# A change to a kernel

A Trainium2 kernel in Tile. Each change is traced through the code before it is run; then its result is given, and at the end why.

## The reference

~~~python
import numpy as np
def setup_inputs():
    B, S, H = (8, 2048, 2560)
    return {'scores': np.random.randn(B, S, S).astype(np.float32), 'values': np.random.randn(B, S, H).astype(np.float32)}
def reference(scores, values):
    best_j = np.argmax(scores, axis=2)
    B, S, H = values.shape
    b_idx = np.arange(B)[:, None]
    gathered = values[b_idx, best_j, :].copy()
    out = np.zeros_like(values)
    np.add.at(out, (b_idx, best_j, slice(None)), gathered)
    return out.astype(np.float32)
import numpy as _np_drawn
_drawn = setup_inputs
def setup_inputs():
    _np_drawn.random.seed(108825833)
    return _drawn()
~~~

## The kernel

This version passes the check below.

~~~python
import copy
from contextlib import ExitStack
import concourse.bass as bass
import concourse.tile as tile
from concourse import bass_utils, mybir
from concourse._compat import with_exitstack
FP32 = mybir.dt.float32
BF16 = mybir.dt.bfloat16
INT32 = mybir.dt.int32
U32 = mybir.dt.uint32
ALU = mybir.AluOpType
P = 128
def copy_rows(nc, out, in_, idx, bound):
    eng = nc.gpsimd
    n, h = out.shape
    src = eng.lower_ap_dma(in_, for_indirect_dma=True)
    dst = eng.lower_ap_dma(out, for_indirect_dma=True)
    ind = eng.lower_ap_dma(idx, for_indirect_dma=True)
    src = copy.replace(src[0], dynamic_ap_info=mybir.DynamicAccessPatternInfo(
        actual_ap=[[h, n], [1, h]], indirect_dim_max_index=in_.shape[0],
        offset_expr=[mybir.DynamicAccessPatternOffsetExpr(
            aff_expr=mybir.DynamicAccessPatternOffsetExprAffExpr(arg_id=1, kind="IndirectArgId"), coef=h)]))
    ins = mybir.InstDMACopy(name=nc.get_next_instruction_name(), engine=mybir.EngineType.Pool, queue="qPoolDynamic",
                            mode="Copy", oob_is_err=False, ins=[src, ind[0], mybir.RegisterAccess(regref=bound.name, dtype=mybir.dt.int32)], outs=[dst[0]])
    return eng.add_instruction(ins)
@with_exitstack
def kernel_body(
    ctx: ExitStack,
    tc: tile.TileContext,
    scores: bass.AP,
    values: bass.AP,
    out: bass.AP,
):
    nc = tc.nc
    B, S, S2 = scores.shape
    _, _, H = values.shape
    assert S == S2
    NT = S // P
    last_row = nc.gpsimd.to_reg(B * S - 1)
    BIG = float(1 << 24)
    values_flat = values.rearrange("b s h -> (b s) h")
    out_flat = out.rearrange("b s h -> (b s) h")
    consts = ctx.enter_context(tc.tile_pool(name="consts", bufs=1))
    spool = ctx.enter_context(tc.tile_pool(name="spool", bufs=7))
    small = ctx.enter_context(tc.tile_pool(name="small", bufs=4))
    idxp = ctx.enter_context(tc.tile_pool(name="idxp", bufs=2))
    psum_c = ctx.enter_context(tc.tile_pool(name="psum_c", bufs=2, space=bass.MemoryType.PSUM))
    iota_i = consts.tile([P, NT], INT32)
    nc.gpsimd.iota(iota_i[:], pattern=[[P, NT]], base=0, channel_multiplier=1)
    row_f = consts.tile([P, NT], FP32)
    nc.vector.tensor_copy(row_f[:], iota_i[:])
    lane_i = consts.tile([P, P], INT32)
    nc.gpsimd.iota(lane_i[:], pattern=[[1, P]], base=0, channel_multiplier=0)
    lane_f = consts.tile([P, P], FP32)
    nc.vector.tensor_copy(lane_f[:], lane_i[:])
    zrow = consts.tile([P, H], FP32)
    nc.vector.memset(zrow[:], 0.0)
    NB = 8
    vbig = consts.tile([P, NB * H], FP32)
    nc.gpsimd.memset(vbig[:], 0.0)
    vslot = 0
    for b in range(B):
        cnt_ps = psum_c.tile([P, NT], FP32)
        for t in range(NT):
            s_tile = spool.tile([P, S], FP32)
            nc.sync.dma_start(out=s_tile[:], in_=scores[b, t * P:(t + 1) * P, :])
            mx = small.tile([P, 8], FP32)
            nc.vector.max(out=mx[:], in_=s_tile[:])
            am = small.tile([P, 8], U32)
            nc.vector.max_index(out=am[:], in_max=mx[:], in_values=s_tile[:])
            lo = small.tile([P, 1], U32)
            nc.vector.tensor_single_scalar(out=lo[:], in_=am[:, 0:1], scalar=P - 1, op=ALU.bitwise_and)
            hi = small.tile([P, 1], U32)
            nc.vector.tensor_single_scalar(out=hi[:], in_=am[:, 0:1], scalar=7, op=ALU.logical_shift_right)
            oh_lo = small.tile([P, P], BF16)
            nc.vector.tensor_scalar(out=oh_lo[:], in0=lane_f[:], scalar1=lo[:, 0:1], scalar2=None, op0=ALU.is_equal)
            oh_hi = small.tile([P, NT], BF16)
            nc.vector.tensor_scalar(out=oh_hi[:], in0=lane_f[:, 0:NT], scalar1=hi[:, 0:1], scalar2=None, op0=ALU.is_equal)
            nc.tensor.matmul(out=cnt_ps[:], lhsT=oh_lo[:], rhs=oh_hi[:], start=(t == 0), stop=(t == NT - 1))
        cnt = idxp.tile([P, NT], FP32)
        nc.vector.tensor_copy(cnt[:], cnt_ps[:])
        def row_list(name, op, c):
            big = idxp.tile([P, NT], FP32, name=name + "_big")
            nc.vector.tensor_scalar(out=big[:], in0=cnt[:], scalar1=c, scalar2=BIG, op0=op, op1=ALU.mult)
            rf = idxp.tile([P, NT], FP32, name=name + "_f")
            nc.vector.scalar_tensor_tensor(out=rf[:], in0=big[:], scalar=float(b * S), in1=row_f[:], op0=ALU.add, op1=ALU.add)
            ri = idxp.tile([P, NT], INT32, name=name + "_i")
            nc.vector.tensor_copy(ri[:], rf[:])
            return ri
        one_i = row_list("one", ALU.not_equal, 1.0)
        zero_i = row_list("zero", ALU.is_gt, 0.0)
        many_i = row_list("many", ALU.is_lt, 2.0)
        for t in range(NT):
            v_tile = vbig[:, vslot * H:(vslot + 1) * H]
            vslot = (vslot + 1) % NB
            nc.gpsimd.indirect_dma_start(
                out=v_tile, out_offset=None, in_=values_flat[:, :],
                in_offset=bass.IndirectOffsetOnAxis(ap=many_i[:, t:t + 1], axis=0),
                bounds_check=B * S - 1, oob_is_err=False)
            copy_rows(nc, out[b, t * P:(t + 1) * P, :], values_flat[:, :], one_i[:, t:t + 1], last_row)
            nc.gpsimd.indirect_dma_start(
                out=out_flat[:, :], out_offset=bass.IndirectOffsetOnAxis(ap=zero_i[:, t:t + 1], axis=0),
                in_=zrow[:], in_offset=None,
                bounds_check=B * S - 1, oob_is_err=False)
            nc.scalar.activation(out=v_tile, in_=v_tile, func=mybir.ActivationFunctionType.Copy, bias=0.0, scale=cnt[:, t:t + 1])
            nc.gpsimd.indirect_dma_start(
                out=out_flat[:, :], out_offset=bass.IndirectOffsetOnAxis(ap=many_i[:, t:t + 1], axis=0),
                in_=v_tile, in_offset=None,
                bounds_check=B * S - 1, oob_is_err=False)
_INS = ['scores', 'values']
_OUTS = [((8, 2048, 2560), 'float32')]
def kernel(**inputs):
    import numpy as _np
    import concourse.bacc as _bacc
    import concourse.tile as _tile
    from concourse import mybir as _mybir
    from concourse.bass_utils import run_bass_kernel_spmd as _run
    nc = _bacc.Bacc("TRN2", target_bir_lowering=False, num_devices=1)
    arrays, args = {}, []
    for name in _INS:
        a = _np.ascontiguousarray(inputs[name])
        if a.dtype.kind in "iu":
            a = a.astype(_np.int64)
        arrays[f"in_{name}_dram"] = a
        args.append(nc.dram_tensor(f"in_{name}_dram", a.shape, _mybir.dt.from_np(a.dtype), kind="ExternalInput").ap())
    for i, (shape, dtype) in enumerate(_OUTS):
        dt = _mybir.dt.from_np(_np.dtype(dtype))
        args.append(nc.dram_tensor(f"out_{i}_dram", shape, dt, kind="ExternalOutput").ap())
    with _tile.TileContext(nc) as tc:
        kernel_body(tc, *args)
    r = _run(nc, [arrays], core_ids=[0])
    got = tuple(r.results[0][f"out_{i}_dram"] for i in range(len(_OUTS)))
    return got[0]
~~~

## The check

Each version is built for the chip and then run in the instruction-level simulator with its race detector on. The run must end, and the outputs must be finite and agree with the reference within bounds. A version can fail by a data race, a semaphore race, a deadlock, NaN or inf, wrong values, a read of memory that it has not written, or a refusal by the build. The simulator fills memory that was never written with NaN and refuses most reads of bytes that still belong to an earlier tile. Tile gives a tile its slot at its first write; tiles of one tag take their slots in the order in which the code first writes them, while other ready work may be reordered; a deadlock over slots is found when the kernel is built.

## Change 1, to the kernel above

~~~diff
--- before.py
+++ after.py
@@ -12,16 +12,16 @@
 P = 128
 def copy_rows(nc, out, in_, idx, bound):
     eng = nc.gpsimd
-    n, h = out.shape
-    src = eng.lower_ap_dma(in_, for_indirect_dma=True)
-    dst = eng.lower_ap_dma(out, for_indirect_dma=True)
+    n, h = in_.shape
+    src = eng.lower_ap_dma(in_, for_indirect_dma=True)[0]
+    dst = eng.lower_ap_dma(out, for_indirect_dma=True)[0]
     ind = eng.lower_ap_dma(idx, for_indirect_dma=True)
-    src = copy.replace(src[0], dynamic_ap_info=mybir.DynamicAccessPatternInfo(
-        actual_ap=[[h, n], [1, h]], indirect_dim_max_index=in_.shape[0],
+    dst = copy.replace(dst, dynamic_ap_info=mybir.DynamicAccessPatternInfo(
+        actual_ap=[[h, n], [1, h]], indirect_dim_max_index=out.shape[0],
         offset_expr=[mybir.DynamicAccessPatternOffsetExpr(
             aff_expr=mybir.DynamicAccessPatternOffsetExprAffExpr(arg_id=1, kind="IndirectArgId"), coef=h)]))
     ins = mybir.InstDMACopy(name=nc.get_next_instruction_name(), engine=mybir.EngineType.Pool, queue="qPoolDynamic",
-                            mode="Copy", oob_is_err=False, ins=[src, ind[0], mybir.RegisterAccess(regref=bound.name, dtype=mybir.dt.int32)], outs=[dst[0]])
+                            mode="Copy", oob_is_err=False, ins=[src, ind[0], mybir.RegisterAccess(regref=bound.name, dtype=mybir.dt.int32)], outs=[dst])
     return eng.add_instruction(ins)
 @with_exitstack
 def kernel_body(
@@ -53,11 +53,14 @@
     nc.gpsimd.iota(lane_i[:], pattern=[[1, P]], base=0, channel_multiplier=0)
     lane_f = consts.tile([P, P], FP32)
     nc.vector.tensor_copy(lane_f[:], lane_i[:])
-    zrow = consts.tile([P, H], FP32)
+    zrow = consts.tile([P, H], BF16)
     nc.vector.memset(zrow[:], 0.0)
     NB = 8
     vbig = consts.tile([P, NB * H], FP32)
     nc.gpsimd.memset(vbig[:], 0.0)
+    def writes_out(ins):
+        tc.declare_no_dep(ins.ins, group="out", reason="disjoint rows")
+        tc.add_to_no_dep_group("out", ins.ins)
     vslot = 0
     for b in range(B):
         cnt_ps = psum_c.tile([P, NT], FP32)
@@ -97,16 +100,16 @@
                 out=v_tile, out_offset=None, in_=values_flat[:, :],
                 in_offset=bass.IndirectOffsetOnAxis(ap=many_i[:, t:t + 1], axis=0),
                 bounds_check=B * S - 1, oob_is_err=False)
-            copy_rows(nc, out[b, t * P:(t + 1) * P, :], values_flat[:, :], one_i[:, t:t + 1], last_row)
-            nc.gpsimd.indirect_dma_start(
+            writes_out(copy_rows(nc, out_flat[:, :], values[b, t * P:(t + 1) * P, :], one_i[:, t:t + 1], last_row))
+            writes_out(nc.gpsimd.indirect_dma_start(
                 out=out_flat[:, :], out_offset=bass.IndirectOffsetOnAxis(ap=zero_i[:, t:t + 1], axis=0),
                 in_=zrow[:], in_offset=None,
-                bounds_check=B * S - 1, oob_is_err=False)
+                bounds_check=B * S - 1, oob_is_err=False))
             nc.scalar.activation(out=v_tile, in_=v_tile, func=mybir.ActivationFunctionType.Copy, bias=0.0, scale=cnt[:, t:t + 1])
-            nc.gpsimd.indirect_dma_start(
+            writes_out(nc.gpsimd.indirect_dma_start(
                 out=out_flat[:, :], out_offset=bass.IndirectOffsetOnAxis(ap=many_i[:, t:t + 1], axis=0),
                 in_=v_tile, in_offset=None,
-                bounds_check=B * S - 1, oob_is_err=False)
+                bounds_check=B * S - 1, oob_is_err=False))
 _INS = ['scores', 'values']
 _OUTS = [((8, 2048, 2560), 'float32')]
 def kernel(**inputs):
~~~

### Trace

1. The hunks in order.
 - `copy_rows`: `n, h` now come from `in_.shape`. The dynamic pattern moves from `src` to `dst`, with `indirect_dim_max_index=out.shape[0]`. The operands stay `[src, ind[0], bound]`.
 - `zrow`: FP32 becomes BF16, in pool `consts`, shape [128, 2560].
 - A new helper `writes_out` puts an instruction in no-dep group "out".
 - The row copy becomes a scatter: source `values[b, t*P:(t+1)*P, :]`, destination `out_flat[:, :]`, index `one_i[:, t:t+1]`. It is wrapped.
 - The zero scatter and the many scatter are wrapped; the gather and the activation are not.

2. Do the shapes in `copy_rows` still fit? `in_` is a [128, 2560] slice, so n = 128 and h = 2560. `actual_ap=[[2560,128],[1,2560]]` describes 128 rows, and the index operand holds 128 entries. `out.shape[0]` is 8*2048 = 16384, and `last_row` is 16383. With `coef=h`, index r lands at element r*2560 of `out_flat`, which has row pitch 2560. `arg_id=1` still names `ind[0]`, which is still ins[1]. Had `n` stayed with `out.shape`, it would have been 16384; the changed line `n, h = in_.shape` prevents that.

3. Does the row copy keep its meaning? `row_f[p,t]` is t*128+p, from iota pattern `[[P, NT]]` and channel_multiplier 1. `one_i` is b*2048 + t*128 + p where cnt equals 1, else that plus 2^24.
 - b=0, t=0, p=5 with cnt 1: index 5. The source partition row is values[0,5], and the target is out row 5.
 - b=3, t=7, p=10: index 6144+896+10 = 7050. The source is values[3, 906], flat row 7050, the same row.
 - b=7, t=15, p=127: index 14336+2047 = 16383, equal to the bound and allowed.
 An index of at least 2^24 exceeds 16383, and `oob_is_err=False` drops that row. Source and destination row agree on every trip.

4. Are the count and rounding safe? Counts are small integers in FP32 PSUM, and one-hot values in BF16 are exact. Past 2^24, FP32 spacing is 2, so the out-of-range index may round by one, yet it stays far above 16383. In-range indices are exact.

5. Is every out row written exactly once? cnt 0: `zero_i` is in range (`is_gt 0` false), `one_i` is out (`not_equal 1` true), `many_i` is out (`is_lt 2` true). cnt 1: only `one_i`, since `is_gt 0` and `is_lt 2` are both true. cnt 2 or more: only `many_i`. Each row index appears in one t column and one partition of one b. No in-range index repeats within a DMA, so the Trainium skill's DMA rule that scatter indices be unique within one DMA is met for the rows written. Every row receives a write from one instruction.
 In the old code, the static destination tile with skipped rows covered the same cnt 1 rows.

6. Does BF16 `zrow` work? The DMA has a BF16 source and an FP32 destination, which is a cast. The Trainium skill's DMA page allows a cast only for DMAs issued from GpSimd. This call is `nc.gpsimd.indirect_dma_start`, so the engine is right. Zero casts to 0.0 exactly. Both sides hold 128*2560 elements, and the offset is taken on the FP32 destination, so source width does not move it. `nc.vector.memset(zrow[:], 0.0)` writes all 2560 columns before use. Space shrinks by 5120 bytes per partition.

7. Which edges does the group take away? The helper names members only: the one, zero and many scatters. Pairs inside the group share out (written), `zrow` (read only), values (read only) and index tiles (read only). `v_tile` is read by the many scatter and written by no member. So the only conflicts lost inside the group are writes to out against writes to out.
 - Gather to activation to many scatter: gather and activation are outside the group, so the write-then-read edges on `v_tile` remain.
 - Slot reuse: `vslot` goes 0..7, then 0 again at t=8. The gather at t=8 writes bytes read by the many scatter of t=0. The gather is not a member, so that edge remains. At b=1, t=0, vslot is 0 again (16 mod 8), with the same edge to b=0, t=8.
 - Index tiles: `idxp` has 2 slots per tag, so b=2 reuses those of b=0. Its writers are Vector instructions outside the group, which still wait for the scatters' reads.
 - `zrow` memset against the zero scatter: the memset is outside the group, so the edge remains.

8. Are the now unordered writes to out a race? The skill's DMA page gives no order to two DMAs on one queue without a completion wait, so issue order closes nothing here. Disjointness must do it. By step 5, out rows of any two members differ: across kinds by cnt, across t and b by the row number. For b=0, t=0, row 5 with cnt 0, only the zero scatter touches bytes 5*10240 to 6*10240-1. Each row is 10240 bytes, a multiple of 512, so no partial-line sharing arises between rows. The real accesses do not overlap. A detector that took the lowered whole-tensor `out_flat` pattern instead of the indexed rows would flag them; the printed lines do not settle which it uses.

9. Does the old order protect something else? Formerly the writes to out chained each scatter behind the previous. Now a scatter need not wait for the previous one. Nothing reads out, so only the end of the kernel needs them all, and the tail drain is outside the diff. Semaphores for these DMAs are generated, not written by hand. Reads by several in-flight scatters must each be waited for by slot reuse; each read is tracked as its own access, so the waits do not rely on the removed chain.

10. Does the helper's call form hold? `writes_out` takes `.ins` from the result of both `indirect_dma_start` and `copy_rows`. The latter returns `eng.add_instruction(ins)`. What that returns is not printed; nothing visible contradicts an `.ins` field.

11. Does `v_tile` ever expose NaN? `nc.gpsimd.memset(vbig[:], 0.0)` fills all 8 slots before the first gather, so skipped rows hold zeros or old finite data. Scaled leftovers are never scattered, since `many_i` drops them. Repeated scaling could grow a stale row only if it is never refreshed: counts are 0 or 1 there unless many, in which case the gather refreshes it.

12. Weighing: rows, bounds, cast and slot reuse all close. The riskiest new access is the trio of unordered scatters into `out_flat`. The masks `not_equal 1.0`, `is_gt 0.0` and `is_lt 2.0` with the unique `row_f` close it by making the rows disjoint. The residual risk is a detector that judges by whole-tensor pattern, then a builder refusal. The forecast is a pass.

Verdict before the run: it passes the check (chance of passing: 72 in 100).

### Result

The version passed the check. It also gave the right result on a Trainium2 chip.

## Why change 1 passed

A near version failed with a data race:

~~~text
RaceCondition: Single-core race (core 0)
WRITE(out_0_dram) without proper synchronization with prior op WRITE(out_0_dram) that updates DMASW0_49 to 16, but this WRITE only waited on DMASW0_49 >= 0. Both are SDMA packets (numbered per (queue, engine) ring, over the whole run, in the order their producers registered them): prior is packets on SWDGE queue 0 (qPoolDynamic) engines 0,1,2,3,4,5,6,7,8,9,10,11,12,13,14,15 (#0 on engine 0); current is packet #2 on SWDGE queue 0 (qPoolDynamic) engine 0: same ring (engine 0), but no packet from #0 up to (not including) #2 carries DMB or WB, and a bit on the later packet itself orders nothing be [cut]
[cut]
~~~

From that version to this one:

~~~diff
--- before.py
+++ after.py
@@ -13,14 +13,14 @@
 def copy_rows(nc, out, in_, idx, bound):
     eng = nc.gpsimd
-    n, h = out.shape
-    src = eng.lower_ap_dma(in_, for_indirect_dma=True)
-    dst = eng.lower_ap_dma(out, for_indirect_dma=True)
+    n, h = in_.shape
+    src = eng.lower_ap_dma(in_, for_indirect_dma=True)[0]
+    dst = eng.lower_ap_dma(out, for_indirect_dma=True)[0]
     ind = eng.lower_ap_dma(idx, for_indirect_dma=True)
-    src = copy.replace(src[0], dynamic_ap_info=mybir.DynamicAccessPatternInfo(
-        actual_ap=[[h, n], [1, h]], indirect_dim_max_index=in_.shape[0],
+    dst = copy.replace(dst, dynamic_ap_info=mybir.DynamicAccessPatternInfo(
+        actual_ap=[[h, n], [1, h]], indirect_dim_max_index=out.shape[0],
         offset_expr=[mybir.DynamicAccessPatternOffsetExpr(
             aff_expr=mybir.DynamicAccessPatternOffsetExprAffExpr(arg_id=1, kind="IndirectArgId"), coef=h)]))
     ins = mybir.InstDMACopy(name=nc.get_next_instruction_name(), engine=mybir.EngineType.Pool, queue="qPoolDynamic",
-                            mode="Copy", oob_is_err=False, ins=[src, ind[0], mybir.RegisterAccess(regref=bound.name, dtype=mybir.dt.int32)], outs=[dst[0]])
+                            mode="Copy", oob_is_err=False, ins=[src, ind[0], mybir.RegisterAccess(regref=bound.name, dtype=mybir.dt.int32)], outs=[dst])
     return eng.add_instruction(ins)
 @with_exitstack
@@ -54,5 +54,5 @@
     lane_f = consts.tile([P, P], FP32)
     nc.vector.tensor_copy(lane_f[:], lane_i[:])
-    zrow = consts.tile([P, H], FP32)
+    zrow = consts.tile([P, H], BF16)
     nc.vector.memset(zrow[:], 0.0)
     NB = 8
@@ -101,5 +101,5 @@
                 in_offset=bass.IndirectOffsetOnAxis(ap=many_i[:, t:t + 1], axis=0),
                 bounds_check=B * S - 1, oob_is_err=False)
-            writes_out(copy_rows(nc, out[b, t * P:(t + 1) * P, :], values_flat[:, :], one_i[:, t:t + 1], last_row))
+            writes_out(copy_rows(nc, out_flat[:, :], values[b, t * P:(t + 1) * P, :], one_i[:, t:t + 1], last_row))
             writes_out(nc.gpsimd.indirect_dma_start(
                 out=out_flat[:, :], out_offset=bass.IndirectOffsetOnAxis(ap=zero_i[:, t:t + 1], axis=0),
~~~

The three writers of `out_flat` lose their mutual order through `writes_out`, so only disjoint rows keep them safe. The masks `ALU.not_equal, 1.0`, `ALU.is_gt, 0.0` and `ALU.is_lt, 2.0` put each row in exactly one list, and `row_f` numbers rows uniquely. The other rows are pushed past the bound by `BIG`. The new `copy_rows` carries the indices on `dst`, so its write too is confined to the listed rows.

The near version had the same group and masks, but `copy_rows` wrote a static `out[b, t * P:(t + 1) * P, :]` and carried the index on the source. Its destination pattern named all 128 rows, including those the zero and many scatters write. The message reports two writes to `out_0_dram` on one ring, packets #0 and #2, with no barrier and a wait of only `DMASW0_49 >= 0`. It does not name the instructions. Row copies of different tiles name different rows, and the passing run shows that the indexed scatters are accepted as disjoint, so one of the two writes is a static row copy and the other a zero or many scatter; the message does not settle which scatter. The passing kernel before the change had that static copy too, but without `writes_out` Tile ordered the writes.

The deciding rule is twofold. The Trainium skill's DMA page says one queue does not order two DMAs. The two runs indicate that the checker judges a write by its destination's indexed rows, or by the whole tile when the destination is static.

The trace in hindsight. Steps 5 and 8 decided it: the masks make the rows disjoint, and disjointness must replace order because queue order gives none. Step 5 noted that the old destination was a static tile, but did not ask what that would mean inside the group.

Step 8 left open whether the detector takes the whole `out_flat` pattern; the pass settles that it accepts these indexed scatters as disjoint. Step 10 rested on the unprinted return of `eng.add_instruction(ins)`; the pass settles that `.ins` works on it. The pass also settles the BF16 to FP32 cast of step 6, and the chip run gave the right result.

To carry over. When writes to one DRAM tensor are declared free of dependencies, check that each write's destination itself carries the index that limits its rows; masking rows through the source index of a static destination left a reported race here.
